# Two-layer hybrid trunk: attention, pooling and convolution branches, gated feed-forward

A Trainium2 kernel in Tile, and a series of changes to it. Each change is traced through the code, then its result is given.

The kernel runs a two-layer trunk over 512 tokens and 1024 features, with `x` held in SBUF and weights streamed in and split into high and low float32r parts, so that `mm3` forms each product from three matmuls. Attention runs beside the main matmul stream: `attention` and `unit` are generators in `fibers`, and `tick()`, called from `mm3`, resumes each one when its yielded count of ticks has passed. Each `unit` handles one tile of 128 queries for a pair of heads: scores go to PSUM, the vector and scalar engines form the masked softmax, TensorE transposes it, and a product with `v` follows in `po`. PSUM is four one-bank "mm" slots and two two-bank "pair" slots. All matmuls and transposes keep program order on TensorE, while tile releases, data dependences and, where the code asks for them, `pin` and `issue_after` order the other engines.

## The inputs

The reference program's inputs, by name, type and shape:

~~~text
x: float32 [1, 512, 1024]
c: float32 [1, 1024]
positions: int32 [1, 512]
norm1_w: float32 [2, 1024]
norm2_w: float32 [2, 1024]
w_ada: float32 [2, 1024, 6144]
b_ada: float32 [2, 6144]
w_in: float32 [2, 1024, 5632]
pool_w: float32 [2, 4, 64, 64]
pool_scale: float32 [2, 256]
conv_w: float32 [2, 3, 256]
q_norm_w: float32 [2, 64]
k_norm_w: float32 [2, 64]
p_pool: float32 [2, 256, 1024]
p_conv: float32 [2, 256, 1024]
p_attn: float32 [2, 512, 1024]
w_out: float32 [2, 1024, 1024]
w_gate: float32 [2, 1024, 2816]
w_up: float32 [2, 1024, 2816]
w_down: float32 [2, 2816, 1024]
~~~

## The kernel

This version passes the check below. Parts that the changes do not touch are left out, as marked.

~~~python
import math
from collections import deque
from contextlib import ExitStack, nullcontext
import numpy as np
import concourse.bass as bass
import concourse.tile as tile
from concourse import mybir
from concourse._compat import with_exitstack
from concourse.masks import make_identity
F32 = mybir.dt.float32
F32R = mybir.dt.float32r
BF16 = mybir.dt.bfloat16
I32 = mybir.dt.int32
AF = mybir.ActivationFunctionType
ALU = mybir.AluOpType
AX = mybir.AxisListType
PSUM = bass.MemoryType.PSUM
P = 128
D = 1024
S = 512
L = 2
KT = D // P
HEADS = 8
HD = 64
PAIRS = HEADS // 2
TT = S // P
ROPE = HD // 4
HALF = ROPE // 2
THETA = 500000.0
WINDOWS = (2, 4, 8, 16)
NWIN = max(WINDOWS)
BLOCK = 256
DFF = 2816
NF = DFF // P
EPS = 1e-6
NEG = -1e30
SCALE = 1.0 / math.sqrt(HD)
C_BLOCKS = 8
FH = NF // 2
FA = 3
PARTS = ((3, 1, 1), (0, 0, 3), (0, 0, 2), (0, 0, 3))
SUMS_AHEAD = 4
DOTS = (8, 8, 2, 0)
RAW, BIG = 3, 46
C_N1, C_N2, C_ADA, C_PS, C_CW = 0, 8, 16, 64, 66
C_QK = 72
NCOL = 74
SH1, SC1, G1, SH2, SC2, G2 = range(6)
TWO_PI = 2.0 * math.pi
# ... lines 50 to 52 left out
ROUND = 1.5 * 2.0**23
PI_SAFE = 3.1415925
WARM = 9
# ... lines 56 to 59 left out
def hybrid_trunk(ctx, tc, xT, ws, ada, cols, pool_w, qk_w, crow, pos, con, out):
    nc = tc.nc
    V, A, T = nc.vector, nc.scalar, nc.tensor
    const = ctx.enter_context(tc.tile_pool(name="const", bufs=1))
    big = ctx.enter_context(tc.tile_pool(name="big", bufs=BIG))
    wp = ctx.enter_context(tc.tile_pool(name="wp", bufs=4))
    work = ctx.enter_context(tc.tile_pool(name="work", bufs=2))
    small = ctx.enter_context(tc.tile_pool(name="small", bufs=4))
    psum = ctx.enter_context(tc.tile_pool(name="psum", bufs=4, space=PSUM))
    uid = [0]
    def nm(s):
        uid[0] += 1
        return f"{s}{uid[0]}"
    def bigt(dt=F32R):
        return big.tile([P, S], dt, tag="big", name=nm("big"))
    def tmp():
        return work.tile([P, S], F32, tag="tmp", name=nm("tmp"), bufs=5)
    def ps_mm():
        return psum.tile([P, S], F32, tag="mm", name=nm("mm"), bufs=4)
    def ps_pair():
        return psum.tile([P, 2, S], F32, tag="pair", name=nm("pair"), bufs=2)
    def w4(shape, dt=F32):
        return work.tile(shape, dt, tag="w4", name=nm("w4"), bufs=6)
    def sm(shape, dt=F32, tag="sm", bufs=8):
        return small.tile(shape, dt, tag=tag, name=nm(tag), bufs=bufs)
    f32 = lambda ap: ap.bitcast(F32)
    TICK = 4 * S
# ... lines 87 to 90 left out
    def run_bulk(amount):
        credit[0] = min(credit[0] + amount, 4.0)
        while bulk and credit[0] >= 0:
            cost, fn = bulk.popleft()
            credit[0] -= cost
            fn()
    def flush_bulk():
        while bulk:
            bulk.popleft()[1]()
    def tick():
        for f in list(fibers):
            f[0] -= 1
            if f[0] <= 0:
                n = next(f[1], None)
                if n is None:
                    fibers.remove(f)
                else:
                    f[0] = n
        run_bulk(bulk_rate[0])
    def drain():
        while fibers:
            tick()
    def matmul(*a, **k):
        tc.keep_in_program_order(T.matmul(*a, **k))
    def pin(ins):
        return tc.keep_in_program_order(ins)
    def transpose(*a):
        tc.keep_in_program_order(T.transpose(*a))
    def mm3(o, lhs, rhs, start, stop, main=True, **more):
        matmul(o, lhs[0], rhs[0], start=start, stop=False, **more)
        matmul(o, lhs[0], rhs[1], start=False, stop=False, **more)
        matmul(o, lhs[1], rhs[0], start=False, stop=stop, **more)
        if main:
            clock[0] += o.shape[-1]
            if clock[0] >= TICK:
                clock[0] -= TICK
                tick()
    def cut(pair, *ix):
        return pair[0][ix], pair[1][ix]
    def table(func, after):
        A.activation(sm([P, 1], tag="tab", bufs=1), after, func)
    blank = const.tile([P, 1], F32, name="blank")
    V.memset(blank, 0.0)
    table(AF.Silu, blank)
    x = [const.tile([P, S], F32, name=f"x{k}") for k in range(KT)]
    colt = const.tile([P, L, NCOL], F32, name="colt")
    cont = const.tile([P, con.shape[1]], F32, name="cont")
    qkw = const.tile([P, L, 2, ROPE], F32, name="qkw")
    post = const.tile([P, TT], I32, name="post")
    csil = const.tile([P, D], F32, name="csil")
# ... lines 141 to 146 left out
    INVC = [cont[:, 4:4 + NWIN], cont[:, 4 + NWIN:4 + 2 * NWIN]]
    FREQ = cont[:, 4 + 2 * NWIN:4 + 2 * NWIN + HALF]
    ident = const.tile([P, P], F32, name="ident")
    make_identity(nc, ident)
    ones_r = const.tile([P, P], F32R, name="ones")
    ones = f32(ones_r)
    nc.gpsimd.memset(ones, 1.0)
    mask = const.tile([P, P], F32, name="mask")
# ... lines 155 to 157 left out
    epst = const.tile([P, 1], F32, name="epst")
# ... lines 159 to 165 left out
    def runs(l, blocks):
        i = 0
        while i < len(blocks):
            off, n, at = place[blocks[i]]
            j = i + 1
            while j < len(blocks) and place[blocks[j]] == (off, n, at + j - i):
                j += 1
            src = ws[l, off:off + n * P * P].rearrange("(p f) -> p f", p=P)
            yield i, j - i, src[:, at * P:(at + j - i) * P]
            i = j
    def fetch(tile, l, blocks):
        for i, n, src in runs(l, blocks):
            nc.sync.dma_start(tile[:, i:i + n].rearrange("p b n -> p (b n)"), src)
    HK = KT // 2
    class Sums:
        def __init__(self, l, m, j):
            self.l, self.m, self.j = l, m, j
        def blocks(self, kk, jj):
            return [(self.m, kk * HK + c, self.j + jj) for c in range(HK)]
        def source(self, kk, jj):
            (_, n, src), = runs(self.l, self.blocks(kk, jj))
            return src
        def begin(self):
            self.s12, self.s43 = w4([P, 2, HK * P]), w4([P, 2, HK * P])
            targets = ((self.s12[:, 0], (1, 1)), (self.s43[:, 1], (0, 0)))
            for dst, _ in targets:
                nc.gpsimd.dma_start(dst, self.source(0, 1))
            for dst, other in targets:
                nc.gpsimd.dma_start(dst, self.source(*other), accum_op=ALU.add)
        def first(self):
            raw = rawt()
            fetch(raw, self.l, self.blocks(0, 0) + self.blocks(1, 0))
            flat = raw.rearrange("p (g b) n -> p g (b n)", g=2)
            pin(V.tensor_add(self.s12[:, 1], self.s12[:, 0], flat[:, 0]))
            pin(V.tensor_add(self.s43[:, 0], self.s12[:, 1], flat[:, 1]))
            return split_w(raw, C_BLOCKS)
        def sums(self, which):
            t = (self.s12, self.s43)[which]
            return split_w(t.rearrange("p g (b n) -> p (g b) n", n=P), C_BLOCKS)
    class GateUp:
        SUBS = 7
        def __init__(self, l, j):
            self.l, self.pair = l, [Sums(l, m, j) for m in ("gate", "up")]
        def begin(self):
            for s in self.pair:
                s.begin()
        def load(self, sub):
            if sub < 2:
                return self.pair[sub].first()
            if sub < 6:
                return self.pair[sub % 2].sums(sub // 2 - 1)
            raw = rawt()
            fetch(raw, self.l, self.pair[0].blocks(1, 1) + self.pair[1].blocks(1, 1))
            return split_w(raw, C_BLOCKS)
    def feed_forward():
        column = lambda m, n: [(m, k, n) for k in range(KT)]
        j0 = 0
        for along, single, pairs in PARTS:
# ... lines 224 to 226 left out
            for _ in range(single):
                yield from (column("gate", j), column("up", j))
                j += 1
            for _ in range(pairs):
                yield j
                j += 2
            down = [("down", k, n) for n in range(KT) for k in range(j0, j)]
            yield from (down[i:i + C_BLOCKS] for i in range(0, len(down), C_BLOCKS))
            j0 = j
    items = []
    for l in range(L):
        first_part = [b for b in _plan() if b[0][0] not in ("gate", "up", "down")]
        for blocks in first_part + list(feed_forward()):
            if isinstance(blocks, int):
# ... lines 241 to 244 left out
    at = [0, 0]
    loaded = deque()
    hold, dots_after, last_split, scaled = [None], [None], [None], [None]
    def rawt():
        return wp.tile([P, C_BLOCKS, P], F32, tag="raw", name=nm("raw"), bufs=RAW)
    def split_w(raw, n):
        hi = wp.tile([P, C_BLOCKS, P], F32R, tag="whi", name=nm("whi"), bufs=5)
        A.activation(hi[:, :n], raw[:, :n], AF.Copy)
        lo = wp.tile([P, C_BLOCKS, P], F32R, tag="wlo", name=nm("wlo"), bufs=5)
        with tc.issue_after(hold[0].ins) if hold[0] is not None else nullcontext():
            ins = V.tensor_sub(lo[:, :n], raw[:, :n], f32(hi)[:, :n])
        pin(ins)
        return hi, lo
    split_after, last_hi = [None], [None]
    fetch_after = [None]
    def load_w():
        while at[1] < min(at[0] + 1 + SUMS_AHEAD, len(items)):
            sums, sub = items[at[1]]
            if sums is not None and sub == 0:
                sums.begin()
            at[1] += 1
        sums, what = items[at[0]]
        at[0] += 1
        if sums is not None:
            return sums.load(what)
        l, blocks = what
        raw = rawt()
        with tc.issue_after(fetch_after[0].ins) if fetch_after[0] is not None else nullcontext():
            fetch(raw, l, blocks)
        with tc.issue_after(split_after[0].ins) if split_after[0] is not None else nullcontext():
            return split_w(raw, len(blocks))
    ahead_now = [4]
    def next_w(ahead=None):
        ahead = ahead_now[0] if ahead is None else ahead
        while at[0] < len(items) and len(loaded) <= ahead:
            loaded.append(load_w())
        return loaded.popleft()
    def wblk(w, b):
        return w[0][:, b, :], w[1][:, b, :]
    def wrow(w, b0):
        return (w[0][:, b0:b0 + 4, :].rearrange("p b n -> p (b n)"),
                w[1][:, b0:b0 + 4, :].rearrange("p b n -> p (b n)"))
    mod = [const.tile([P, 6, KT], F32, name=f"mod{l}") for l in range(L)]
    amod = [[const.tile([P, KT], F32, name=f"am{l}{i}") for i in range(2)] for l in range(L)]
    def fold_scale(l, i, j0, j1):
        part = SC1 if i == 0 else SC2
        nw = colt[:, l, (C_N1 if i == 0 else C_N2) + j0:(C_N1 if i == 0 else C_N2) + j1]
        V.scalar_tensor_tensor(amod[l][i][:, j0:j1], mod[l][:, part, j0:j1], 1.0, nw,
                               op0=ALU.add, op1=ALU.mult)
    def ada_dot(aw, l, part, j):
        return V.scalar_tensor_tensor(aw, aw, 1.0, csil, op0=ALU.mult, op1=ALU.mult,
                                      accum_out=mod[l][:, part, j:j + 1])
    def issued_after(ins):
        return tc.issue_after(ins.ins) if ins is not None else nullcontext()
    def ada_first_load(j, after=None, parts=(SC1, SH1)):
        tiles = {}
        for part in parts:
            tiles[part] = w4([P, D])
            with issued_after(after):
                nc.sync.dma_start(tiles[part], ada[0, part, j])
        return tiles
    first_dots = {}
    abias = const.tile([P, KT], F32, name="abias")
    minus = const.tile([P, KT], F32, name="minus")
    def ada_first(j, tiles, part):
        first_dots[j, part] = pin(ada_dot(tiles[part], 0, part, j))
        m = mod[0][:, part, j:j + 1]
        if part == SC1:
            ins = A.activation(amod[0][0][:, j:j + 1], m, AF.Identity, scale=minus[:, j:j + 1],
                               bias=abias[:, j:j + 1])
        else:
            ins = A.activation(m, m, AF.Identity, bias=colt[:, 0, C_ADA + part * KT + j:C_ADA + part * KT + j + 1])
        if j == 0:
            pin(ins)
    def ada_step(l, part, j, early):
        aw = wp.tile([P, D], F32, tag="raw", name=nm("raw"), bufs=RAW) if early else w4([P, D])
        nc.sync.dma_start(aw, ada[l, part, j])
        with tc.issue_after(dots_after[0].ins) if dots_after[0] is not None else nullcontext():
            ins = ada_dot(aw, l, part, j)
        pin(ins)
    def ada_end(l, part):
        m = mod[l][:, part]
        V.tensor_add(m, m, colt[:, l, C_ADA + part * KT:C_ADA + (part + 1) * KT])
        if part in (SC1, SC2):
            fold_scale(l, 0 if part == SC1 else 1, 0, KT)
        if part == G1:
            V.tensor_scalar(m, m, 0.5, None, op0=ALU.mult)
    def ada_tasks(l, parts, early=False):
        out = []
        for part in parts:
            for j in range(KT):
                out.append((1.2, lambda part=part, j=j: ada_step(l, part, j, early)))
            out.append((0.2, lambda part=part: ada_end(l, part)))
        return out
    cosc = const.tile([P, TT, ROPE], F32, name="cosc")
    sins = const.tile([P, TT, ROPE], F32, name="sins")
    def rotary():
        posf = const.tile([P, TT], F32, name="posf")
        pin(V.tensor_copy(posf, post))
        ang = const.tile([P, TT, HALF], F32, name="ang")
        pin(V.tensor_mul(ang, posf.unsqueeze(2).to_broadcast([P, TT, HALF]),
                     FREQ.unsqueeze(1).to_broadcast([P, TT, HALF])))
        for which in range(2):
            y = sm([P, TT, HALF], tag="rope", bufs=4)
            pin(V.tensor_scalar(y, ang, 1.0 / TWO_PI, 0.25 * which, op0=ALU.mult, op1=ALU.add))
            pin(V.tensor_scalar(y, y, ROUND, ROUND, op0=ALU.add, op1=ALU.subtract))
            r = sm([P, TT, HALF], tag="rope", bufs=4)
            pin(V.scalar_tensor_tensor(r, y, -RED1, ang, op0=ALU.mult, op1=ALU.add))
            pin(V.scalar_tensor_tensor(r, y, -RED2, r, op0=ALU.mult, op1=ALU.add))
            pin(V.scalar_tensor_tensor(r, y, -RED3, r, op0=ALU.mult, op1=ALU.add))
            pin(V.tensor_scalar(r, r, 0.5 * math.pi * which, PI_SAFE, op0=ALU.add, op1=ALU.min))
            pin(V.tensor_scalar(r, r, -PI_SAFE, None, op0=ALU.max))
            dst = (sins, cosc)[which]
            pin(A.activation(dst[:, :, :HALF], r, AF.Sin))
            pin(V.tensor_copy(dst[:, :, HALF:], dst[:, :, :HALF]))
    class Norm:
        def __init__(self, one=False):
            self.one = one
            self.low = []
            self.acc = bigt(F32)
            self.last = bigt(F32)
            self.sums = [(bigt(), bigt()) for _ in range(1 if one else 2)]
            self.rstd = bigt(F32)
            self.hi = [bigt() for _ in range(KT)]
            self.lo = [bigt() for _ in range(KT)]
        def add(self, k, lo, hi):
            if k == 0:
                A.activation(self.acc[:, lo:hi], x[k][:, lo:hi], AF.Square)
            elif k < KT - 1:
                sq = tmp()
                A.activation(sq[:, lo:hi], x[k][:, lo:hi], AF.Square)
                V.tensor_add(self.acc[:, lo:hi], self.acc[:, lo:hi], sq[:, lo:hi])
                if k == KT - 2 and not self.one:
                    self.split(0, self.acc[:, lo:hi], lo, hi)
            elif self.one:
                c = slice(lo, hi)
                pin(V.tensor_mul(self.last[:, c], x[k][:, c], x[k][:, c]))
                pin(V.tensor_add(self.acc[:, c], self.acc[:, c], self.last[:, c]))
                self.split(0, self.acc[:, c], lo, hi)
            else:
                c = slice(lo, hi)
                A.activation(self.sums[1][0][:, c], x[k][:, c], AF.Square)
                pin(V.tensor_mul(self.last[:, c], x[k][:, c], x[k][:, c]))
                pin(V.tensor_sub(self.sums[1][1][:, c], self.last[:, c], f32(self.sums[1][0])[:, c]))
        def split(self, i, src, lo, hi):
            c = slice(lo, hi)
            A.activation(self.sums[i][0][:, c], src, AF.Copy)
            V.tensor_sub(self.sums[i][1][:, c], src, f32(self.sums[i][0])[:, c])
        def stat(self, lo, hi, bank):
            parts = [t for s in self.sums for t in s]
            for n, t in enumerate(parts):
                matmul(bank[:, lo:hi], ones_r, t[:, lo:hi], start=(n == 0), stop=(n == len(parts) - 1))
            self.newton(lo, hi, bank)
        def newton(self, lo, hi, bank):
            n = hi - lo
            ss = bank[:, lo:hi]
            y, t = tmp(), tmp()
            A.activation(y[:, :n], ss, AF.Abs_reciprocal_sqrt, bias=epst, scale=1.0 / D)
            V.scalar_tensor_tensor(t[:, :n], ss, D * EPS, y[:, :n], op0=ALU.add, op1=ALU.mult)
            V.scalar_tensor_tensor(t[:, :n], t[:, :n], -0.5 / D, y[:, :n], op0=ALU.mult, op1=ALU.mult)
# ... lines 405 to 407 left out
        def apply(self, l, i, k, lo, hi):
            a = amod[l][i][:, k:k + 1]
            sh = mod[l][:, SH1 if i == 0 else SH2, k:k + 1]
            t = tmp()
            behind = self.low[-2] if lo > 0 and k == 2 else None
            with tc.issue_after(behind.ins) if behind is not None else nullcontext():
                ins = V.scalar_tensor_tensor(t[:, lo:hi], x[k][:, lo:hi], a, self.rstd[:, lo:hi],
                                             op0=ALU.mult, op1=ALU.mult)
            if k == 0:
                scaled[0] = ins
            A.activation(self.hi[k][:, lo:hi], t[:, lo:hi], AF.Identity, bias=sh)
            ins = V.scalar_tensor_tensor(self.lo[k][:, lo:hi], t[:, lo:hi], sh,
                                         f32(self.hi[k])[:, lo:hi], op0=ALU.add, op1=ALU.subtract)
            self.low.append(ins)
            if i == 1:
                A.activation(self.h[k][:, lo:hi], t[:, lo:hi], AF.Identity, bias=sh)
            return ins
        def first_scaled(self, k):
            self.t = tmp()
            pin(V.scalar_tensor_tensor(self.t, x[k], amod[0][0][:, k:k + 1], self.rstd,
                                       op0=ALU.mult, op1=ALU.mult))
        def first_hi(self, k):
            last_hi[0] = A.activation(self.hi[k], self.t, AF.Identity, bias=mod[0][:, SH1, k:k + 1])
        def first_lo(self, k):
            pin(V.scalar_tensor_tensor(self.lo[k], self.t, mod[0][:, SH1, k:k + 1], f32(self.hi[k]),
                                       op0=ALU.add, op1=ALU.subtract))
        def k(self, k):
            return self.hi[k], self.lo[k]
    def split_from(src, scale=None):
        hi, lo = bigt(), bigt()
        if scale is None:
            A.activation(hi, src, AF.Copy)
            last_split[0] = V.tensor_sub(lo, src, f32(hi))
        else:
            A.activation(hi, src, AF.Copy, scale=scale)
            V.scalar_tensor_tensor(lo, src, scale, f32(hi), op0=ALU.mult, op1=ALU.subtract)
        return hi, lo
    def second(nrm, l, i, bank):
        hold[0] = None
        nrm.stat(BLOCK, S, bank)
        for k, lo, hi in HALVES[3:]:
            nrm.apply(l, i, k, lo, hi)
        loaded.append(load_w())
        for k, lo, hi in REST:
            nrm.apply(l, i, k, lo, hi)
    HALVES = [(k, h * BLOCK, (h + 1) * BLOCK) for h in range(2) for k in range(3)]
    REST = [(k, 0, S) for k in range(3, KT)]
    def rsqrt_small(ss, shape, n):
        v, y, t = sm(shape, tag="rq", bufs=3), sm(shape, tag="rq", bufs=3), sm(shape, tag="rq", bufs=3)
        V.tensor_scalar(v, ss, 1.0 / n, EPS, op0=ALU.mult, op1=ALU.add)
        yi = y.bitcast(I32)
        V.tensor_scalar(yi, v.bitcast(I32), 1, None, op0=ALU.arith_shift_right)
        V.tensor_scalar(yi, yi, -1.0, float(0x5F3759DF), op0=ALU.mult, op1=ALU.add)
        for _ in range(4):
            V.tensor_mul(t, v, y)
            V.scalar_tensor_tensor(t, t, -0.5, y, op0=ALU.mult, op1=ALU.mult)
            V.scalar_tensor_tensor(y, t, 1.5, y, op0=ALU.add, op1=ALU.mult)
        return y
    def qk_evac(which, qk, ss, t, src):
        A.activation(qk[t][:, which], src.rearrange("p (h d) -> p h d", d=HD), AF.Copy)
        sq = tmp()
        A.activation(sq, src, AF.Square)
        V.tensor_reduce(ss[:, t, which, :], sq.rearrange("p (h d) -> p h d", d=HD), axis=AX.X, op=ALU.add)
    def rope_tables(l):
        wc, wsn = sm([P, TT, 2, ROPE], tag="rtab", bufs=2), sm([P, TT, 2, ROPE], tag="rtab", bufs=2)
        for o, src in ((wc, cosc), (wsn, sins)):
            V.tensor_mul(o, src.unsqueeze(2).to_broadcast([P, TT, 2, ROPE]),
                         qkw[:, l].unsqueeze(1).to_broadcast([P, TT, 2, ROPE]))
        return wc, wsn
    def rope(qk, t, wc, wsn):
        shape = [P, 2, HEADS, ROPE]
        r = tmp()
        rot = r[:, :2 * P].rearrange("p (w h d) -> p w h d", h=HEADS, d=ROPE)
        crs = r[:, 2 * P:].rearrange("p (w h d) -> p w h d", h=HEADS, d=ROPE)
        q = qk[t][:, :, :, 0:ROPE]
        V.tensor_mul(rot, q, wc[:, t].unsqueeze(2).to_broadcast(shape))
        V.tensor_mul(crs, q, wsn[:, t].unsqueeze(2).to_broadcast(shape))
        V.tensor_sub(q[:, :, :, 0:HALF], rot[:, :, :, 0:HALF], crs[:, :, :, HALF:ROPE])
        V.tensor_add(q[:, :, :, HALF:ROPE], rot[:, :, :, HALF:ROPE], crs[:, :, :, 0:HALF])
    def to_features(l, qk, which, hp):
        pt = ps_mm()
        for t in range(TT):
            transpose(pt[:, t * P:(t + 1) * P],
                      qk[t][:, which, 2 * hp:2 * hp + 2, :].rearrange("p h d -> p (h d)"), ident)
        return split_from(pt, scale=colt[:, l, C_QK + which:C_QK + which + 1])
    GAP = (2, 3, 3, 3)
    WAIT = (2, 3, 3, 2)
    first_two, last_one = {}, {}
    def unit(hp, i, q, k, v, y, nrq, prq):
        w = P * (i + 1)
        def scores(o, i, n):
            for z, (qa, ka) in enumerate(((0, 0), (0, 1), (1, 0))):
                for a in range(2):
                    r = slice(a * HD, (a + 1) * HD)
                    matmul(o[:, a], q[qa][r, i * P:(i + 1) * P], k[ka][r, :n], start=(z == 0), stop=(z == 2))
        if i == 0:
            s = first_two[hp] = ps_pair()
            for u in range(2):
                scores(s[:, :, u * BLOCK:(u + 1) * BLOCK], u, BLOCK)
            diag = s.rearrange("p a (g c) -> p a g c", c=P)[:, :, 0:TT:TT - 1]
            V.tensor_add(diag, diag, mask.unsqueeze(1).unsqueeze(1).to_broadcast([P, 2, 2, P]))
        elif i == 1:
            s = first_two.pop(hp)[:, :, BLOCK:]
        elif i == 2:
            s, last_one[hp] = ps_pair(), ps_pair()
            for u, o in ((2, s), (3, last_one[hp])):
                scores(o[:, :, :(u + 1) * P], u, (u + 1) * P)
        else:
            s = last_one.pop(hp)
        cell = lambda: sm([P, 2], tag="asm", bufs=16)
        nsc, sc = nrq[:, i, 2 * hp:2 * hp + 2], prq[:, i, 2 * hp:2 * hp + 2]
        m, nb, den = cell(), cell(), cell()
        pr = [tmp() for _ in range(2)]
        if w <= BLOCK:
            V.tensor_reduce(m, s[:, :, :w], axis=AX.X, op=ALU.max)
            V.tensor_mul(nb, m, nsc)
            for a in range(2):
                A.activation(pr[a][:, :w], s[:, a, :w], AF.Exp, bias=nb[:, a:a + 1],
                             scale=sc[:, a:a + 1], accum_out=den[:, a:a + 1])
        else:
            past, own, diag = s[:, :, :BLOCK], s[:, :, BLOCK:w], s[:, :, i * P:w]
            gs, under, mp, nbp, d2 = cell(), cell(), cell(), cell(), cell()
            V.tensor_reduce(gs, past, axis=AX.X, op=ALU.add)
            V.tensor_reduce(mp, past, axis=AX.X, op=ALU.max)
            V.tensor_mul(under, gs, sc)
            V.tensor_scalar(under, under, NEG * BLOCK * SCALE, None, op0=ALU.is_lt)
            V.tensor_add(diag, diag, mask.unsqueeze(1).to_broadcast([P, 2, P]))
            V.scalar_tensor_tensor(mp, under, NEG, mp, op0=ALU.mult, op1=ALU.add)
            V.tensor_reduce(m, own, axis=AX.X, op=ALU.max)
            V.tensor_max(m, m, mp)
            V.tensor_mul(nb, m, nsc)
            V.scalar_tensor_tensor(nbp, under, NEG, nb, op0=ALU.mult, op1=ALU.add)
            if i == TT - 1:
                yield 1
            for a in range(2):
                A.activation(pr[a][:, BLOCK:w], own[:, a], AF.Exp, bias=nb[:, a:a + 1],
                             scale=sc[:, a:a + 1], accum_out=den[:, a:a + 1])
            for a in range(2):
                A.activation(pr[a][:, :BLOCK], past[:, a], AF.Exp, bias=nbp[:, a:a + 1],
                             scale=sc[:, a:a + 1], accum_out=d2[:, a:a + 1])
            V.tensor_add(den, den, d2)
        V.reciprocal(den, den)
        for a in range(2):
            V.tensor_scalar(pr[a][:, :w], pr[a][:, :w], den[:, a:a + 1], None, op0=ALU.mult)
        yield WAIT[i]
        pt = [None] * 2
        for aa in ([0, 1],) if i < 2 else ([0], [1]):
            n = len(aa)
            tp = ps_mm().rearrange("p (j a q) -> p j a q", a=n, q=P)[:, :i + 1]
            for a in aa:
                for j in range(i + 1):
                    transpose(tp[:, j, a - aa[0], :], pr[a][:, j * P:(j + 1) * P], ident)
            both = w4([P, i + 1, n, 2, P], F32R)
            A.activation(both[:, :, :, 0], tp, AF.Copy)
            V.tensor_sub(both[:, :, :, 1], tp, f32(both)[:, :, :, 0])
            for a in aa:
                pt[a] = both[:, :, a - aa[0]]
        yield 2
        po = (s[:, 0] if i >= 2 else ps_mm()).rearrange("p (a h q) -> p a h q", a=2, h=2)
        for a in range(2):
            for j in range(i + 1):
                matmul(po[:, a].rearrange("p h q -> p (h q)"), v[hp // 2][j][:, hp % 2 * 2 + a].rearrange("p h d -> p (h d)"),
                       pt[a][:, j].rearrange("p h q -> p (h q)"), start=(j == 0), stop=(j == i))
        c = slice(i * P, (i + 1) * P)
        t = tmp()
        part, total = t[:HD, :2 * P].rearrange("p (a q) -> p a q", a=2), t[:, 2 * P:3 * P]
        A.activation(part, po[HD:, :, 0], AF.Copy)
        V.tensor_add(part, part, po[:HD, :, 1])
        for a in range(2):
            V.tensor_add(total[a * HD:(a + 1) * HD], part[:, a], po[:HD, a, 0])
        if i == 1:
            yield 1
        A.activation(y[0][:, c], total, AF.Copy)
        V.tensor_sub(y[1][:, c], total, f32(y[0])[:, c])
    def start(gen):
        n = next(gen, None)
        if n is not None:
            fibers.append([n, gen])
    def attention(l, qk, v, nrq, prq, y_attn):
        for hp in range(PAIRS):
            q = to_features(l, qk, 0, hp)
            yield 1
            k = to_features(l, qk, 1, hp)
            y = bigt(), bigt()
            y_attn.append(y)
            yield 2
            for i in range(TT):
                start(unit(hp, i, q, k, v, y, nrq, prq))
                if i < TT - 1:
                    yield GAP[i]
            yield 1
    scratch = ps_pair()
    norm = Norm()
    rows = [ps_mm(), ps_mm()]
    for i in range(WARM):
        if i == 5:
            transpose(scratch[:, 0, :KT], c8, ident[:KT, :KT])
            A.activation(ccol, scratch[:, 0, :KT], AF.Silu)
            table(AF.Abs_reciprocal_sqrt, ccol[:, 0:1])
        if i == 6:
            for j in range(KT):
                transpose(rows[j // 4][:, j % 4 * P:(j % 4 + 1) * P], ccol[:, j:j + 1].to_broadcast([P, P]), ident)
        matmul(scratch[:, 1, :P], ones, ones, start=True, stop=True)
    first = [ada_first_load(0, None, (SC1,))]
    step = []
    pin(V.tensor_scalar(minus, colt[:, 0, C_N1:C_N1 + KT], -1.0, None, op0=ALU.mult))
    pin(V.scalar_tensor_tensor(abias, colt[:, 0, C_ADA + SC1 * KT:C_ADA + (SC1 + 1) * KT], 1.0,
                               minus, op0=ALU.add, op1=ALU.mult))
    sq = [bigt(F32) for _ in range(KT)]
    for k in range(KT):
        if k == 0 or (k % 2 == 1 and k < KT - 1):
            step.append(pin(V.tensor_mul(sq[k], x[k], x[k])))
        else:
            if k in (2, 4):
                h = k // 2 - 1
                pin(A.activation(csil[:, h * S:(h + 1) * S], rows[h], AF.Copy))
            pin(A.activation(sq[k], x[k], AF.Square))
        if k % 2 == 1:
            step.append(pin(V.tensor_add(sq[k], sq[k - 1], sq[k])))
            matmul(scratch[:, 0], ones, sq[k], start=(k == 1), stop=(k == KT - 1))
    first[0].update(ada_first_load(0, step[3], (SH1,)))
    idle = ps_mm()
    for _ in range(WARM2):
        matmul(idle[:, :P], ones, ones, start=True, stop=True)
    y, y2, t = bigt(F32), bigt(F32), bigt(F32)
    A.activation(y, scratch[:, 0], AF.Abs_reciprocal_sqrt, bias=epst, scale=1.0 / D)
    split_after[0] = A.activation(y2, y, AF.Square, scale=(0.5 / D) ** 0.5)
    ada_first(0, first[0], SC1)
    ada_first(0, first[0], SH1)
    pin(V.scalar_tensor_tensor(t, scratch[:, 0], D * EPS, y2, op0=ALU.add, op1=ALU.mult))
    pin(V.scalar_tensor_tensor(norm.rstd, t, 1.5, y, op0=ALU.subtract, op1=ALU.mult))
    norm.first_scaled(0)
    norm.first_hi(0)
    fetch_after[0] = step[4]
    loaded.append(load_w())
    split_after[0] = last_hi[0]
# ... lines 644 to 658 left out
    for l in range(L):
        col = lambda c, n=1: colt[:, l, c:c + n]
        pair_a, pair_b = ps_pair(), scratch
        q_ps = [ps_mm(), pair_a[:, 0], pair_a[:, 1], pair_b[:, 0]]
        f_ps = [ps_mm(), ps_mm(), ps_mm()]
        held = {}
        for n, (k, lo, hi) in enumerate([(k, 0, S) for k in range(KT)] if l == 0 else HALVES + REST):
            if l == 0:
                if k + 3 < KT:
# ... lines 668 to 676 left out
                if k + 2 < KT:
                    norm.first_lo(k + 2)
            if k not in held:
                held[k] = next_w(0 if l == 0 else (2, 1)[n] if n < 2 else None)
            if l > 0 and n == 3:
                bulk.extend(later)
                bulk_rate[0] = 0.75
            w = held[k]
            h = norm.k(k)
            for t in range(lo // P, hi // P):
                if (l > 0, n, t) == (True, 1, 1):
                    second(norm, l, 0, bank)
                mm3(q_ps[t], cut(h, slice(None), slice(t * P, (t + 1) * P)), wrow(w, 0), k == 0, k == KT - 1)
            for z in range(3):
                mm3(f_ps[z][:, lo:hi], wblk(w, 4 + z), cut(h, slice(None), slice(lo, hi)),
                    k == 0 and lo == 0, k == KT - 1)
        del held
        qk = [w4([P, 2, HEADS, HD]) for _ in range(TT)]
        ss = sm([P, TT, 2, HEADS], tag="ssq", bufs=1)
        for t in range(TT):
            qk_evac(0, qk, ss, t, q_ps[t])
        def feature_tile(o, w):
            for k in range(KT):
                mm3(o, wblk(w, k), norm.k(k), k == 0, k == KT - 1)
        def wide():
            pr = ps_pair()
            groups = [ps_mm(), ps_mm(), pr[:, 0], pr[:, 1]]
            for c in range(4):
                w = next_w()
                order = [(kk, t) for kk in range(2) for t in range(TT)]
                for kk, t in sorted(order, key=lambda o: o[1]) if c == 3 else order:
                    k = 2 * c + kk
                    mm3(groups[t], cut(norm.k(k), slice(None), slice(t * P, (t + 1) * P)),
                        wrow(w, 4 * kk), k == 0, k == KT - 1)
            return groups
        pw = {}
        def pool_weights():
            pwr = tmp()[:, :2 * P].rearrange("p (g n) -> p g n", n=P)
            nc.gpsimd.memset(pwr, 0.0)
            for g in range(4):
                r = slice((g % 2) * HD, (g % 2 + 1) * HD)
                nc.sync.dma_start(pwr[r, g // 2, r], pool_w[l, g])
            pw["h"] = work.tile([P, 2, P], F32R, tag="pwh", name=nm("pwh"), bufs=1)
            pw["l"] = work.tile([P, 2, P], F32R, tag="pwl", name=nm("pwl"), bufs=1)
# ... lines 721 to 723 left out
        def pool_chain(j, src):
# ... lines 725 to 727 left out
            def step(shift):
                a_, b_ = cur[0], bigt(F32)
                V.tensor_copy(b_[:, :shift], a_[:, :shift])
                if (j, shift) in ((0, 2), (1, 8)):
                    V.scalar_tensor_tensor(b_[:, shift:], a_[:, :S - shift], M4 if j == 0 else M16,
                                           a_[:, shift:], op0=ALU.mult, op1=ALU.add)
                else:
                    V.tensor_add(b_[:, shift:], a_[:, :S - shift], a_[:, shift:])
                cur[0] = b_
            def finish():
                s_, po = cur[0], tmp()
                V.scalar_tensor_tensor(po[:, NWIN:], s_[:, NWIN:], INV[:, j:j + 1], u[:, NWIN:],
                                       op0=ALU.mult, op1=ALU.subtract)
                V.tensor_mul(po[:, :NWIN], s_[:, :NWIN], INVC[j])
                V.tensor_sub(po[:, :NWIN], po[:, :NWIN], u[:, :NWIN])
                pooled[j] = split_from(po)
            for shift in ((1, 2) if j == 0 else (1, 2, 4, 8)):
                bulk.append((0.6, lambda shift=shift: step(shift)))
            bulk.append((1.5, finish))
        cv = {}
        def conv_chain(j, z):
            def go():
                c = bigt(F32)
                cv[j] = c
                A.activation(c, z, AF.Copy, scale=col(C_CW + 2 * 2 + j))
                for shift, w in ((1, C_CW + 2), (2, C_CW)):
                    V.scalar_tensor_tensor(c[:, shift:], z[:, :S - shift], col(w + j), c[:, shift:],
                                           op0=ALU.mult, op1=ALU.add)
            bulk.append((1.3, go))
# ... lines 757 to 765 left out
        for j in range(2):
            if j == 1:
                pu = ps_mm()
                feature_tile(pu, next_w())
                uc[1] = bigt(F32)
                A.activation(uc[1], pu, AF.Copy)
            pc = ps_mm()
            feature_tile(pc, next_w())
            flush_bulk()
# ... lines 775 to 781 left out
        k_ps = wide()
        for t in range(TT):
            qk_evac(1, qk, ss, t, k_ps[t])
        flush_bulk()
        y_pool, y_conv = [], []
        wc, wsn = rope_tables(l)
        rs = []
        nrq, prq = sm([P, TT, HEADS], tag="nrq", bufs=2), sm([P, TT, HEADS], tag="nrq", bufs=2)
        def rstds():
            y = rsqrt_small(ss, [P, TT, 2, HEADS], HD)
            rs.append(y)
            V.tensor_scalar(nrq, y[:, :, 0], -SCALE, None, op0=ALU.mult)
            V.tensor_scalar(prq, y[:, :, 0], SCALE, None, op0=ALU.mult)
        def scale_k(t):
            V.tensor_mul(qk[t][:, 1], qk[t][:, 1], rs[0][:, t, 1].unsqueeze(2).to_broadcast([P, HEADS, HD]))
        bulk.append((1.6, rstds))
        for t in range(TT):
            bulk.append((1.5, lambda t=t: (scale_k(t), rope(qk, t, wc, wsn))))
        bulk.extend(gains[4:])
        v_ps = wide()
        v = [[bigt().rearrange("p (n h d) -> p n h d", n=4, h=2) for _ in range(TT)] for _ in range(2)]
        for t in range(TT):
            for half in range(2):
                src = v_ps[t][:, half * BLOCK:(half + 1) * BLOCK].rearrange("p (n d) -> p n d", d=HD)
                o = v[half][t]
                A.activation(o[:, :, 0], src, AF.Copy)
                V.tensor_sub(o[:, :, 1], src, f32(o)[:, :, 0])
        flush_bulk()
        m01, y_attn = [], []
        fibers.append([3, attention(l, qk, v, nrq, prq, y_attn)])
        for j in range(2):
            pb = ps_mm()
            feature_tile(pb, next_w())
            V.tensor_mul(cv[j], pb, cv[j])
            y_conv.append(split_from(cv[j]))
            pp = ps_mm()
            mm3(pp, (pw["h"][:, j, :], pw["l"][:, j, :]), pooled[j], True, True)
            y_pool.append(split_from(pp, scale=col(C_PS + j)))
# ... lines 820 to 823 left out
        def gate():
            g = ps_mm()
            feature_tile(g, next_w())
            sg = bigt(F32)
            A.activation(sg, g, AF.Tanh, scale=0.5)
            return sg
        def gated(sg, branch):
            V.scalar_tensor_tensor(sg, sg, 1.0, branch, op0=ALU.add, op1=ALU.mult)
        pcw = None
        for j in range(KT):
# ... lines 834 to 836 left out
            b0 = 4 * (j % 2)
            p1, p2 = ps_mm(), ps_mm()
            for z in range(2):
                mm3(p1, wblk(pcw, b0 + z), y_pool[z], z == 0, z == 1)
# ... lines 841 to 849 left out
        for step, j in GATE2:
# ... lines 851 to 855 left out
            if j % 2 == 0:
                aw_ = next_w()
            p1 = ps_mm()
            for z in range(PAIRS):
                mm3(p1, wblk(aw_, 4 * (j % 2) + z), y_attn[z], z == 0, z == PAIRS - 1)
            t = sg2.pop(j)
            gated(t, p1)
            V.tensor_add(t, t, m01[j])
            merged.append(split_from(t))
        flush_bulk()
        def residual(k, src, lo, hi, part):
            V.scalar_tensor_tensor(x[k][:, lo:hi], src, mod[l][:, part, k:k + 1], x[k][:, lo:hi],
                                   op0=ALU.mult, op1=ALU.add)
        def tail(src_of, wblk_of, part, nk, nrm, last, lead=None, halved=2):
# ... lines 870 to 880 left out
            for h in range(2):
                c = slice(h * BLOCK, (h + 1) * BLOCK)
                for n in range(KT - halved, KT):
                    o = ps_mm()
                    for k in range(nk):
# ... lines 886 to 888 left out
                        mm3(o[:, :BLOCK], wblk_of(n, k), cut(src_of(k), slice(None), c), k == 0, k == nk - 1)
                    wait = hold[0] is not None and halved == 2 and (h, n) == (1, KT - halved)
                    with tc.issue_after(scaled[0].ins) if wait else nullcontext():
                        residual(n, o[:, :BLOCK], h * BLOCK, (h + 1) * BLOCK, part)
# ... lines 893 to 899 left out
            def __init__(self, per, few=2):
                self.per, self.few, self.w = per, few, {}
            def __call__(self, n, k):
                b = n * self.per + k
                c = b // C_BLOCKS
                if c not in self.w:
                    self.w[c] = next_w(2 if n >= KT - self.few else None)
                return wblk(self.w[c], b % C_BLOCKS)
        def lead(nrm, ll, i, bank):
            def go():
                nrm.stat(0, BLOCK, bank)
                rest(slice(0, 1))
            def rest(which=slice(1, 3)):
                for k, lo, hi in HALVES[which]:
                    hold[0] = nrm.apply(ll, i, k, lo, hi)
            return go, rest
# ... lines 916 to 926 left out
        def glu(g, u):
            t = tmp()
            A.activation(t, g, AF.Silu)
            V.tensor_mul(t, u, t)
            act.append(split_from(t))
# ... lines 932 to 948 left out
        def group(o, w, g, name, start):
            for c in range(HK):
                mm3(o, wblk(w, 4 * g + c), forms[c][name], start and c == 0, c == HK - 1,
                    skip_group_check=not start)
# ... lines 953 to 1057 left out
def _blocks(w):
    k, n = w.shape
    return w.reshape(k // P, P, n // P, P).transpose(0, 2, 1, 3)
# ... lines 1061 to 1086 left out
def _stream(**w):
    w = {m: _blocks(v) for m, v in w.items()}
    return np.concatenate([np.stack([w[m][k, n] for m, k, n in chunk], axis=1).reshape(-1)
                           for chunk in _plan()])
def _columns(v):
    return np.asarray(v).reshape(-1, P).T
# ... lines 1093 to 1103 left out
def _qk_columns(w):
    v = np.concatenate([np.ones(ROPE, np.float32), w[ROPE:]])
    return np.concatenate([v, v])[:, None]
# ... lines 1107 to 1123 left out
def kernel(**inputs):
# ... lines 1125 to 1128 left out
    args = {k: nc.dram_tensor(f"in_{k}", v.shape, mybir.dt.from_np(v.dtype), kind="ExternalInput").ap()
            for k, v in arrays.items()}
    out = nc.dram_tensor("out_0", (D, S), F32, kind="ExternalOutput").ap()
# ... lines 1132 to 1136 left out
~~~

## The check

Each version is built for the chip and then run in the instruction-level simulator with its race detector on. The run must end, and the outputs must be finite and agree with the reference within bounds. A version can fail by a data race (a PSUM bank conflict among them), a semaphore race, a deadlock, NaN or inf, wrong values, a read of memory that it has not written, or a refusal by the build. The simulator fills memory that was never written with NaN and refuses most reads of bytes that still belong to an earlier tile. Tile gives a tile its slot at its first write; tiles of one tag take their slots in the order in which the code first writes them, while other ready work may be reordered; a deadlock over slots is found when the kernel is built.

## Change 1, to the kernel above

~~~diff
--- before.py
+++ after.py
@@ -525,13 +525,12 @@
                 A.activation(pr[a][:, :w], s[:, a, :w], AF.Exp, bias=nb[:, a:a + 1],
                              scale=sc[:, a:a + 1], accum_out=den[:, a:a + 1])
         else:
-            past, own, diag = s[:, :, :BLOCK], s[:, :, BLOCK:w], s[:, :, i * P:w]
+            past, own = s[:, :, :BLOCK], s[:, :, BLOCK:w]
             gs, under, mp, nbp, d2 = cell(), cell(), cell(), cell(), cell()
             V.tensor_reduce(gs, past, axis=AX.X, op=ALU.add)
             V.tensor_reduce(mp, past, axis=AX.X, op=ALU.max)
             V.tensor_mul(under, gs, sc)
             V.tensor_scalar(under, under, NEG * BLOCK * SCALE, None, op0=ALU.is_lt)
-            V.tensor_add(diag, diag, mask.unsqueeze(1).to_broadcast([P, 2, P]))
             V.scalar_tensor_tensor(mp, under, NEG, mp, op0=ALU.mult, op1=ALU.add)
             V.tensor_reduce(m, own, axis=AX.X, op=ALU.max)
             V.tensor_max(m, m, mp)
~~~

This removes the `diag` slice and the `V.tensor_add` that added `mask` to it in the branch of `unit` for wide tiles. Two things are to be checked: whether the diagonal blocks of `s` for `i` of 2 and 3 carry the causal `mask` before `own` reaches the max and the `AF.Exp`, and whether no later statement of that branch still reads `diag`.

The wide branch reads its own block in `V.tensor_reduce(m, own, axis=AX.X, op=ALU.max)` and in the `AF.Exp` over `own[:, a]`. For `i` of 2, `own` is columns 256 to 383, which is exactly the diagonal block. For `i` of 3 it is columns 256 to 511, with the diagonal in 384 to 511.

Both score tiles come from `s, last_one[hp] = ps_pair(), ps_pair()`, and `scores` fills them with plain products over all `(u + 1) * P` keys. The one `mask` add left in `unit` stands under `if i == 0:` and works on `first_two[hp]`, another tile, for units 0 and 1 only. So nothing masks tiles 2 and 3: query 256 gives weight to keys 257 to 383, and `den` counts them.

The deleted add was the only reader of this branch's `diag`; the `i == 0` branch assigns its own. No name is undefined, so the kernel builds and ends, and queries from 256 on, save the last of each tile, attend to future keys: the values are finite and wrong.

Verdict: it gives wrong values.

Result: the version gave wrong values.

~~~text
output 0 (1, 512, 1024): relative error 9.789e-02 (under 2e-2 is asked for); farthest at (0, 319, 880): -0.3495308756828308 for -2.1895270347595215
~~~

## Change 2, to the kernel above

~~~diff
--- before.py
+++ after.py
@@ -490,30 +490,38 @@
             transpose(pt[:, t * P:(t + 1) * P],
                       qk[t][:, which, 2 * hp:2 * hp + 2, :].rearrange("p h d -> p (h d)"), ident)
         return split_from(pt, scale=colt[:, l, C_QK + which:C_QK + which + 1])
-    GAP = (2, 3, 3, 3)
+    ORDER = (1, 0, 2, 3)
+    GAP = (2, 3, 3)
     WAIT = (2, 3, 3, 2)
-    first_two, last_one = {}, {}
+    banks = {}
+    def all_scores(hp, q, k):
+        far, near, short = ps_pair(), ps_pair(), ps_mm().rearrange("p (a n) -> p a n", a=2)
+        place_of = {0: near[:, :, 3 * P:], 1: short, 2: near[:, :, :3 * P], 3: far}
+        streams = []
+        for a, order in enumerate(((1, 0, 2, 3), (2, 1, 0, 3))):
+            r = slice(a * HD, (a + 1) * HD)
+            streams.append(deque((place_of[i][:, a], q[qa][r, i * P:(i + 1) * P], k[ka][r, :(i + 1) * P], z)
+                                 for i in order for z, (qa, ka) in enumerate(((0, 0), (0, 1), (1, 0)))))
+        done = [0, 0]
+        while any(streams):
+            a = 0 if not streams[1] or (streams[0] and done[0] <= done[1]) else 1
+            o, lhs, rhs, z = streams[a].popleft()
+            matmul(o, lhs, rhs, start=(z == 0), stop=(z == 2))
+            done[a] += o.shape[-1]
+        for i in range(TT):
+            banks[hp, i] = near if i == 2 else place_of[i]
+        banks[hp] = near
     def unit(hp, i, q, k, v, y, nrq, prq):
         w = P * (i + 1)
-        def scores(o, i, n):
-            for z, (qa, ka) in enumerate(((0, 0), (0, 1), (1, 0))):
-                for a in range(2):
-                    r = slice(a * HD, (a + 1) * HD)
-                    matmul(o[:, a], q[qa][r, i * P:(i + 1) * P], k[ka][r, :n], start=(z == 0), stop=(z == 2))
+        if i == ORDER[0]:
+            all_scores(hp, q, k)
+        s = banks.pop((hp, i))
         if i == 0:
-            s = first_two[hp] = ps_pair()
-            for u in range(2):
-                scores(s[:, :, u * BLOCK:(u + 1) * BLOCK], u, BLOCK)
-            diag = s.rearrange("p a (g c) -> p a g c", c=P)[:, :, 0:TT:TT - 1]
-            V.tensor_add(diag, diag, mask.unsqueeze(1).unsqueeze(1).to_broadcast([P, 2, 2, P]))
-        elif i == 1:
-            s = first_two.pop(hp)[:, :, BLOCK:]
-        elif i == 2:
-            s, last_one[hp] = ps_pair(), ps_pair()
-            for u, o in ((2, s), (3, last_one[hp])):
-                scores(o[:, :, :(u + 1) * P], u, (u + 1) * P)
-        else:
-            s = last_one.pop(hp)
+            near = banks.pop(hp).rearrange("p a (g c) -> p a g c", c=P)[:, :, 2:]
+            V.tensor_add(near, near, mask.unsqueeze(1).unsqueeze(1).to_broadcast([P, 2, 2, P]))
+        elif i != 2:
+            diag = s[:, :, i * P:]
+            V.tensor_add(diag, diag, mask.unsqueeze(1).to_broadcast([P, 2, P]))
         cell = lambda: sm([P, 2], tag="asm", bufs=16)
         nsc, sc = nrq[:, i, 2 * hp:2 * hp + 2], prq[:, i, 2 * hp:2 * hp + 2]
         m, nb, den = cell(), cell(), cell()
@@ -525,13 +533,12 @@
                 A.activation(pr[a][:, :w], s[:, a, :w], AF.Exp, bias=nb[:, a:a + 1],
                              scale=sc[:, a:a + 1], accum_out=den[:, a:a + 1])
         else:
-            past, own, diag = s[:, :, :BLOCK], s[:, :, BLOCK:w], s[:, :, i * P:w]
+            past, own = s[:, :, :BLOCK], s[:, :, BLOCK:w]
             gs, under, mp, nbp, d2 = cell(), cell(), cell(), cell(), cell()
             V.tensor_reduce(gs, past, axis=AX.X, op=ALU.add)
             V.tensor_reduce(mp, past, axis=AX.X, op=ALU.max)
             V.tensor_mul(under, gs, sc)
             V.tensor_scalar(under, under, NEG * BLOCK * SCALE, None, op0=ALU.is_lt)
-            V.tensor_add(diag, diag, mask.unsqueeze(1).to_broadcast([P, 2, P]))
             V.scalar_tensor_tensor(mp, under, NEG, mp, op0=ALU.mult, op1=ALU.add)
             V.tensor_reduce(m, own, axis=AX.X, op=ALU.max)
             V.tensor_max(m, m, mp)
@@ -591,10 +598,10 @@
             y = bigt(), bigt()
             y_attn.append(y)
             yield 2
-            for i in range(TT):
+            for n, i in enumerate(ORDER):
                 start(unit(hp, i, q, k, v, y, nrq, prq))
-                if i < TT - 1:
-                    yield GAP[i]
+                if n < TT - 1:
+                    yield GAP[n]
             yield 1
     scratch = ps_pair()
     norm = Norm()
~~~

This issues all scores of a head pair in `all_scores`, as two interleaved streams into `far`, `near` and `short`, and runs the units in `ORDER`. Two things are to be checked: whether the two heads' matmuls in `short`'s one bank leave each other's open accumulation intact, and whether the last `po` matmul into `far` precedes the next pair's score matmuls that need its slot.

`short` is one `ps_mm()` tile of 512 fp32 columns, one bank; head 0 owns columns 0 to 255, head 1 columns 256 to 511. By the counts in `done`, head 0's third matmul into it is issued fifth and head 1's first eleventh, so neither `start` clears an open group. The heads' operands do start at partitions 0 and 64, two row tiles writing one bank without a wait, which is a collision. That needs a run, and the build comes first.

Let unit 3 start at tick T. Its `yield 1`, `WAIT[3]` of 2 and `yield 2` put its `po` matmuls, into `s[:, 0]` of `far`, at T+5. `attention` yields 1, 1 and 2 after that start, so the next `all_scores` runs at T+4, ahead in program order.

Tag "pair" has `bufs=2`. The new `near` takes the old `near`'s slot, free after unit 2's `po` at T+2. The new `far` needs the old `far`'s slot, released only after unit 3's `po` is read. That `po` is queued behind the new `far` matmuls, so neither can proceed: deadlock.

Verdict: it deadlocks.

Result: the version deadlocked.

~~~text
DeadlockException: Deadlock detected!
Tile whi359_1789 (needed by I-1790, InstActivation from kernel.py::252) is waiting for a slot of tag 'whi' of pool 'wp' (bufs=5); all of that tag's slots are held by whi278_1410, whi297_1486, whi321_1585, whi335_1659, whi352_1750.
Tile pair342_1700 (needed by I-1721, InstMatmult from kernel.py::114) is waiting for a slot of tag 'pair' of pool 'psum' (bufs=2); all of that tag's slots are held by pair249_1279, pair343_1701.
Tile raw394_1949 (needed by I-1950, InstDMACopy from kernel.py::178) is waiting for a slot of tag 'raw' of pool 'wp' (bufs=3); all of that tag's slots are held by raw358_1787, raw370_1841, raw375_1859.
If the tiles on a line above must be live at the same time, raise bufs= for their tag or give some of them another tag.
  line 1139, in kernel: with tile.TileContext(nc) as tc:
~~~

## Change 3, to the kernel above

~~~diff
--- before.py
+++ after.py
@@ -490,30 +490,38 @@
             transpose(pt[:, t * P:(t + 1) * P],
                       qk[t][:, which, 2 * hp:2 * hp + 2, :].rearrange("p h d -> p (h d)"), ident)
         return split_from(pt, scale=colt[:, l, C_QK + which:C_QK + which + 1])
-    GAP = (2, 3, 3, 3)
+    ORDER = (1, 0, 2, 3)
+    GAP = (2, 2, 2, 3)
     WAIT = (2, 3, 3, 2)
-    first_two, last_one = {}, {}
+    banks = {}
+    def all_scores(hp, q, k):
+        far, near, short = ps_pair(), ps_pair(), ps_mm().rearrange("p (a n) -> p a n", a=2)
+        place_of = {0: near[:, :, 3 * P:], 1: short, 2: near[:, :, :3 * P], 3: far}
+        streams = []
+        for a, order in enumerate(((1, 0, 2, 3), (2, 1, 0, 3))):
+            r = slice(a * HD, (a + 1) * HD)
+            streams.append(deque((place_of[i][:, a], q[qa][r, i * P:(i + 1) * P], k[ka][r, :(i + 1) * P], z)
+                                 for i in order for z, (qa, ka) in enumerate(((0, 0), (0, 1), (1, 0)))))
+        done = [0, 0]
+        while any(streams):
+            a = 0 if not streams[1] or (streams[0] and done[0] <= done[1]) else 1
+            o, lhs, rhs, z = streams[a].popleft()
+            matmul(o, lhs, rhs, start=(z == 0), stop=(z == 2))
+            done[a] += o.shape[-1]
+        for i in range(TT):
+            banks[hp, i] = near if i == 2 else place_of[i]
+        banks[hp] = near
     def unit(hp, i, q, k, v, y, nrq, prq):
         w = P * (i + 1)
-        def scores(o, i, n):
-            for z, (qa, ka) in enumerate(((0, 0), (0, 1), (1, 0))):
-                for a in range(2):
-                    r = slice(a * HD, (a + 1) * HD)
-                    matmul(o[:, a], q[qa][r, i * P:(i + 1) * P], k[ka][r, :n], start=(z == 0), stop=(z == 2))
+        if i == ORDER[0]:
+            all_scores(hp, q, k)
+        s = banks.pop((hp, i))
         if i == 0:
-            s = first_two[hp] = ps_pair()
-            for u in range(2):
-                scores(s[:, :, u * BLOCK:(u + 1) * BLOCK], u, BLOCK)
-            diag = s.rearrange("p a (g c) -> p a g c", c=P)[:, :, 0:TT:TT - 1]
-            V.tensor_add(diag, diag, mask.unsqueeze(1).unsqueeze(1).to_broadcast([P, 2, 2, P]))
-        elif i == 1:
-            s = first_two.pop(hp)[:, :, BLOCK:]
-        elif i == 2:
-            s, last_one[hp] = ps_pair(), ps_pair()
-            for u, o in ((2, s), (3, last_one[hp])):
-                scores(o[:, :, :(u + 1) * P], u, (u + 1) * P)
-        else:
-            s = last_one.pop(hp)
+            near = banks.pop(hp).rearrange("p a (g c) -> p a g c", c=P)[:, :, 2:]
+            V.tensor_add(near, near, mask.unsqueeze(1).unsqueeze(1).to_broadcast([P, 2, 2, P]))
+        elif i != 2:
+            diag = s[:, :, i * P:]
+            V.tensor_add(diag, diag, mask.unsqueeze(1).to_broadcast([P, 2, P]))
         cell = lambda: sm([P, 2], tag="asm", bufs=16)
         nsc, sc = nrq[:, i, 2 * hp:2 * hp + 2], prq[:, i, 2 * hp:2 * hp + 2]
         m, nb, den = cell(), cell(), cell()
@@ -525,13 +533,12 @@
                 A.activation(pr[a][:, :w], s[:, a, :w], AF.Exp, bias=nb[:, a:a + 1],
                              scale=sc[:, a:a + 1], accum_out=den[:, a:a + 1])
         else:
-            past, own, diag = s[:, :, :BLOCK], s[:, :, BLOCK:w], s[:, :, i * P:w]
+            past, own = s[:, :, :BLOCK], s[:, :, BLOCK:w]
             gs, under, mp, nbp, d2 = cell(), cell(), cell(), cell(), cell()
             V.tensor_reduce(gs, past, axis=AX.X, op=ALU.add)
             V.tensor_reduce(mp, past, axis=AX.X, op=ALU.max)
             V.tensor_mul(under, gs, sc)
             V.tensor_scalar(under, under, NEG * BLOCK * SCALE, None, op0=ALU.is_lt)
-            V.tensor_add(diag, diag, mask.unsqueeze(1).to_broadcast([P, 2, P]))
             V.scalar_tensor_tensor(mp, under, NEG, mp, op0=ALU.mult, op1=ALU.add)
             V.tensor_reduce(m, own, axis=AX.X, op=ALU.max)
             V.tensor_max(m, m, mp)
@@ -563,7 +570,7 @@
             for a in aa:
                 pt[a] = both[:, :, a - aa[0]]
         yield 2
-        po = (s[:, 0] if i >= 2 else ps_mm()).rearrange("p (a h q) -> p a h q", a=2, h=2)
+        po = (s[:, 0] if i == 2 else ps_mm()).rearrange("p (a h q) -> p a h q", a=2, h=2)
         for a in range(2):
             for j in range(i + 1):
                 matmul(po[:, a].rearrange("p h q -> p (h q)"), v[hp // 2][j][:, hp % 2 * 2 + a].rearrange("p h d -> p (h d)"),
@@ -591,11 +598,9 @@
             y = bigt(), bigt()
             y_attn.append(y)
             yield 2
-            for i in range(TT):
+            for n, i in enumerate(ORDER):
                 start(unit(hp, i, q, k, v, y, nrq, prq))
-                if i < TT - 1:
-                    yield GAP[i]
-            yield 1
+                yield GAP[n]
     scratch = ps_pair()
     norm = Norm()
     rows = [ps_mm(), ps_mm()]
~~~

This moves the scores into `all_scores` with two interleaved head streams, runs units in `ORDER` with a new `GAP`, and gives unit 3 a `ps_mm` tile for `po`. Two things are to be checked: whether the two heads' matmuls into `short`'s single bank neither collide nor clear an open group, and whether `far` and `near` are released before the next pair's `all_scores` writes its own.

`short` is a single `ps_mm()` tile, 512 fp32 columns in one bank, viewed as 256 columns per head. Following `done`, head 0's matmuls into it are the first, third and fifth issued, and head 1's begin with the eleventh. Head 0's group has had its `stop` by then, so no open group is cleared. But `r` starts at partition 0 for one head and 64 for the other, so these are different row tiles, each writing all 128 partitions of that bank.

The Trainium skill's PSUM page says that different row tiles may not access one bank at the same time and that software must synchronise them. Here `all_scores` issues only matmuls between the fifth and the eleventh, with no reader of `short` and no wait. Program order on TensorE still lets row tiles run concurrently, so the two writes are unordered.

The slots hold. With unit 3 started at T, `far` is last read by its `AF.Exp` at T+1, and `near` serves unit 2's `po` at T+3. The next `all_scores` comes at T+6. The race in `short` remains.

Verdict: it fails with a data race.

Result: the version failed with a data race.

~~~text
PsumBankConflict: PSUM bank conflict (core 0): PE WRITE(mm251_1281) and the earlier PE WRITE(mm251_1281) both use PSUM bank 7, partitions 0-31, and nothing orders them: the earlier instruction is PE instruction #558 and engine PE is only synchronized with PE instructions through #529. PSUM collision: two Tensor Engine matmuls from different row tiles (stationary operands at SBUF partitions 0 and 64, tiling mode 64x128) write the same PSUM bank quadrant (partitions 0-127 and 0-127) without ordering. The PE array runs different row tiles of one tiling mode concurrently; on trn2 this is NRT error 1004 (PSUM_COLLISION) at 4 or more fp32 columns per matmul and silently wrong sums at 1-2 columns. Order the two with a semaphore wait, or put them on different banks. (neuron-cc's scheduler fences such pairs, in a pass concourse does not run; Tile serializes the accesses to each PSUM bank.)
[cut]
~~~

## Change 4, to the kernel above

~~~diff
--- before.py
+++ after.py
@@ -490,48 +490,55 @@
             transpose(pt[:, t * P:(t + 1) * P],
                       qk[t][:, which, 2 * hp:2 * hp + 2, :].rearrange("p h d -> p (h d)"), ident)
         return split_from(pt, scale=colt[:, l, C_QK + which:C_QK + which + 1])
-    GAP = (2, 3, 3, 3)
+    ORDER = (1, 0, 2, 3)
+    GAP = (2, 2, 2, 3)
     WAIT = (2, 3, 3, 2)
-    first_two, last_one = {}, {}
-    def unit(hp, i, q, k, v, y, nrq, prq):
-        w = P * (i + 1)
-        def scores(o, i, n):
+    banks = {}
+    def all_scores(hp, q, k):
+        far, near, short = ps_pair(), ps_pair(), [ps_mm() for _ in range(2)]
+        for i, of in ((1, short), (0, [near[:, a, 3 * P:] for a in range(2)]),
+                      (2, [near[:, a] for a in range(2)]), (3, [far[:, a] for a in range(2)])):
+            w = P * (i + 1)
             for z, (qa, ka) in enumerate(((0, 0), (0, 1), (1, 0))):
                 for a in range(2):
                     r = slice(a * HD, (a + 1) * HD)
-                    matmul(o[:, a], q[qa][r, i * P:(i + 1) * P], k[ka][r, :n], start=(z == 0), stop=(z == 2))
+                    matmul(of[a][:, :w], q[qa][r, i * P:w], k[ka][r, :w], start=(z == 0), stop=(z == 2))
+        banks[hp] = {0: near[:, :, 3 * P:], 1: short, 2: near, 3: far}
+    def unit(hp, i, q, k, v, y, nrq, prq):
+        w = P * (i + 1)
+        if i == ORDER[0]:
+            all_scores(hp, q, k)
+        s = banks[hp][i]
+        heads = [s[a] if i == 1 else s[:, a] for a in range(2)]
         if i == 0:
-            s = first_two[hp] = ps_pair()
-            for u in range(2):
-                scores(s[:, :, u * BLOCK:(u + 1) * BLOCK], u, BLOCK)
-            diag = s.rearrange("p a (g c) -> p a g c", c=P)[:, :, 0:TT:TT - 1]
-            V.tensor_add(diag, diag, mask.unsqueeze(1).unsqueeze(1).to_broadcast([P, 2, 2, P]))
+            both = banks[hp][2].rearrange("p a (g c) -> p a g c", c=P)[:, :, 2:]
+            V.tensor_add(both, both, mask.unsqueeze(1).unsqueeze(1).to_broadcast([P, 2, 2, P]))
         elif i == 1:
-            s = first_two.pop(hp)[:, :, BLOCK:]
-        elif i == 2:
-            s, last_one[hp] = ps_pair(), ps_pair()
-            for u, o in ((2, s), (3, last_one[hp])):
-                scores(o[:, :, :(u + 1) * P], u, (u + 1) * P)
-        else:
-            s = last_one.pop(hp)
+            for h in heads:
+                V.tensor_add(h[:, P:w], h[:, P:w], mask)
+        elif i == 3:
+            V.tensor_add(s[:, :, i * P:], s[:, :, i * P:], mask.unsqueeze(1).to_broadcast([P, 2, P]))
         cell = lambda: sm([P, 2], tag="asm", bufs=16)
         nsc, sc = nrq[:, i, 2 * hp:2 * hp + 2], prq[:, i, 2 * hp:2 * hp + 2]
         m, nb, den = cell(), cell(), cell()
         pr = [tmp() for _ in range(2)]
         if w <= BLOCK:
-            V.tensor_reduce(m, s[:, :, :w], axis=AX.X, op=ALU.max)
+            if i == 0:
+                V.tensor_reduce(m, s[:, :, :w], axis=AX.X, op=ALU.max)
+            else:
+                for a in range(2):
+                    V.tensor_reduce(m[:, a:a + 1], heads[a][:, :w], axis=AX.X, op=ALU.max)
             V.tensor_mul(nb, m, nsc)
             for a in range(2):
-                A.activation(pr[a][:, :w], s[:, a, :w], AF.Exp, bias=nb[:, a:a + 1],
+                A.activation(pr[a][:, :w], heads[a][:, :w], AF.Exp, bias=nb[:, a:a + 1],
                              scale=sc[:, a:a + 1], accum_out=den[:, a:a + 1])
         else:
-            past, own, diag = s[:, :, :BLOCK], s[:, :, BLOCK:w], s[:, :, i * P:w]
+            past, own = s[:, :, :BLOCK], s[:, :, BLOCK:w]
             gs, under, mp, nbp, d2 = cell(), cell(), cell(), cell(), cell()
             V.tensor_reduce(gs, past, axis=AX.X, op=ALU.add)
             V.tensor_reduce(mp, past, axis=AX.X, op=ALU.max)
             V.tensor_mul(under, gs, sc)
             V.tensor_scalar(under, under, NEG * BLOCK * SCALE, None, op0=ALU.is_lt)
-            V.tensor_add(diag, diag, mask.unsqueeze(1).to_broadcast([P, 2, P]))
             V.scalar_tensor_tensor(mp, under, NEG, mp, op0=ALU.mult, op1=ALU.add)
             V.tensor_reduce(m, own, axis=AX.X, op=ALU.max)
             V.tensor_max(m, m, mp)
@@ -563,7 +570,7 @@
             for a in aa:
                 pt[a] = both[:, :, a - aa[0]]
         yield 2
-        po = (s[:, 0] if i >= 2 else ps_mm()).rearrange("p (a h q) -> p a h q", a=2, h=2)
+        po = (s[:, 0] if i == 2 else ps_mm()).rearrange("p (a h q) -> p a h q", a=2, h=2)
         for a in range(2):
             for j in range(i + 1):
                 matmul(po[:, a].rearrange("p h q -> p (h q)"), v[hp // 2][j][:, hp % 2 * 2 + a].rearrange("p h d -> p (h d)"),
@@ -591,11 +598,9 @@
             y = bigt(), bigt()
             y_attn.append(y)
             yield 2
-            for i in range(TT):
+            for n, i in enumerate(ORDER):
                 start(unit(hp, i, q, k, v, y, nrq, prq))
-                if i < TT - 1:
-                    yield GAP[i]
-            yield 1
+                yield GAP[n]
     scratch = ps_pair()
     norm = Norm()
     rows = [ps_mm(), ps_mm()]
~~~

This moves the scores into `all_scores`, gives unit 1 one `ps_mm` tile per head, reorders the units by `ORDER`, and takes unit 3's `po` from `ps_mm`. Two things are to be checked: whether units 0 and 2 can share `near`, with both diagonals masked before they are read, and whether "mm" and "pair" slots come free before the program-ordered matmuls that need them.

`near[:, 0]` and `near[:, 1]` are two banks, one per head; `far` has the same form, and `short` is two one-bank tiles, so no bank takes scores from two row tiles. In each `near` bank unit 0's three matmuls fill columns 384 to 511 and stop before unit 2's fill 0 to 383. The Trainium skill's PSUM page says that a group's first matmul clears the bank's written bits, not its data, so unit 0's scores stay. Unit 0's `both` covers columns 256 to 511, which are unit 2's diagonal and its own; that add precedes unit 0's reduce, and unit 2 starts two ticks later.

Let a pair start at tick t. Its units start at t, t+2, t+4 and t+6. Unit 3's last `AF.Exp` on `far` is at t+7, unit 2's `po` in `near` at t+9, and the next `all_scores` at t+12, so both "pair" slots are free. `short` takes two of four "mm" slots and is read within the same segment, as is every `ps_mm` tile of a unit. Beside attention the printed main stream holds at most two, `p1` and `p2`, and the other two come free through readers that wait only on TensorE work already queued. Four suffice.

Verdict: it passes the check.

Result: the version passed the check.

## Change 5, on top of change 4

~~~diff
--- before.py
+++ after.py
@@ -600,7 +600,9 @@
             yield 2
             for n, i in enumerate(ORDER):
                 start(unit(hp, i, q, k, v, y, nrq, prq))
-                yield GAP[n]
+                if n < TT - 1:
+                    yield GAP[n]
+            yield 1
     scratch = ps_pair()
     norm = Norm()
     rows = [ps_mm(), ps_mm()]
~~~

This replaces the yield of `GAP[3]` after a head pair's last unit with a yield of 1, so the next pair starts two ticks sooner. Two things are to be checked: whether the last uses of `near` and `far` still precede the next pair's `all_scores` matmuls, and whether unit 3's pending `po` and `t` can get "mm" and "tmp" slots beside the next unit's tiles.

Let unit 3 start at tick T. `attention` now yields 1, then 1 after `q` and 2 after `k`, so the next `all_scores` runs at T+4. Unit 2 started at T-2; `WAIT[2]` of 3 and `yield 2` put its `po` into `near` at T+3, with all reads of `po` in that same segment. Unit 3 reads `far` for the last time in its `AF.Exp` calls at T+1, because its `po` is a `ps_mm` tile. Both "pair" slots are therefore used up in program order before T+4.

Unit 3's transposes come at T+3 and its `po` at T+5. At T+4 the new unit 1 takes two "mm" tiles for `short` and reads them out in its first segment, which depends only on TensorE work already queued. Even with `p1` and `p2` open, `po` waits only for those reads.

Of the five "tmp" slots, unit 1's `pr` takes two at T+4. Unit 3's own `pr` went with the transposes at T+3, and its `t` is a third. Both requests are met without a circle.

Verdict: it passes the check.

Result: the version passed the check.

## Change 6, on top of change 4

~~~diff
--- before.py
+++ after.py
@@ -570,7 +570,7 @@
             for a in aa:
                 pt[a] = both[:, :, a - aa[0]]
         yield 2
-        po = (s[:, 0] if i == 2 else ps_mm()).rearrange("p (a h q) -> p a h q", a=2, h=2)
+        po = (s[:, 0] if i >= 2 else ps_mm()).rearrange("p (a h q) -> p a h q", a=2, h=2)
         for a in range(2):
             for j in range(i + 1):
                 matmul(po[:, a].rearrange("p h q -> p (h q)"), v[hp // 2][j][:, hp % 2 * 2 + a].rearrange("p h d -> p (h d)"),
~~~

This lets unit 3, like unit 2, write its `po` product into the first bank of its own score tile instead of a new `ps_mm` tile. Two things are to be checked: whether unit 3's `po` matmuls and their reads come before the next pair's `all_scores` needs the slot of `far`, and whether every read of the scores in `s[:, 0]` precedes the overwrite by `po`.

Let unit 3 start at tick T. Its `yield 1`, `WAIT[3]` of 2 and `yield 2` place its `po` matmuls at T+5, and the reads of `po` through `part` and `total` follow in the same segment. `attention` yields `GAP[3]` of 3, then 1 and 2, so the next `all_scores` runs at T+6. The new `near` takes the slot that unit 2's `po` left at T+3. The new `far` takes the old `far`'s slot, whose last matmuls and readers are one tick ahead in program order, so the release waits on nothing behind it.

Bank `s[:, 0]` of `far` holds only head 0's scores for unit 3. The reduces over `past` and `own` are in the first segment at T, and the `AF.Exp` calls are at T+1. `po` multiplies by `pt`, made from transposes of `pr`, which those `AF.Exp` calls wrote with biases from the reduces. The data itself thus puts every score read before the overwrite. The view is 2 by 2 by 128, exactly 512 columns, and head 0's group stops before head 1's `start`.

Verdict: it passes the check.

Result: the version passed the check.
